# A change to a kernel

A Trainium2 kernel in raw Bass. Each change is traced through the code before it is run; then its result is given, and at the end why.

## The inputs

From the reference program:

~~~python
D_MODEL = 1024
BATCH = 1
SEQ = 256
DEPTH = 2
DEC_BATCH = 1
DEC_SEQ = 32
PAST_LEN = 128
CHUNK = 64
EPS = 1e-6
ROPE_THETA = 10000.0
NEG = -1e30
A_HEADS = 8
A_KV_HEADS = 2
A_GROUP = A_HEADS // A_KV_HEADS
A_HEAD_DIM = 64
WINDOW = 128
WIN_CHUNKS = WINDOW // CHUNK
A_SCALE = A_HEAD_DIM ** -0.5
B_HEADS = 8
B_NOPE = 64
B_ROPE = 32
B_V = 64
B_QK = B_NOPE + B_ROPE
Q_LORA = 256
KV_LORA = 128
B_SCALE = B_QK ** -0.5
Q_BLOCK = 128
MIX_WIDTH = A_HEADS * A_HEAD_DIM + B_HEADS * B_V
S0 = A_HEADS * A_HEAD_DIM
S1 = S0 + A_KV_HEADS * A_HEAD_DIM
S2 = S1 + A_KV_HEADS * A_HEAD_DIM
S3 = S2 + Q_LORA
S4 = S3 + KV_LORA
IN_WIDTH = S4 + B_ROPE
D_FF = 2816
N_EXPERTS = 8
TOP_K = 2
N_DENSE = (DEPTH + 1) // 2
N_MOE = DEPTH // 2
kernel_name = 'hybrid_swa_sink_mla_streaming_step'
~~~

The reference program's inputs, by name, type and shape:

~~~text
x_prompt: float32 [1, 256, 1024]
x_sample: float32 [1, 32, 1024]
cache_swa_k: float32 [2, 1, 128, 2, 64]
cache_swa_v: float32 [2, 1, 128, 2, 64]
cache_mla_ckv: float32 [2, 1, 128, 128]
cache_mla_krope: float32 [2, 1, 128, 32]
ln_attn: float32 [2, 1024]
w_in: float32 [2, 1024, 1184]
a_q_norm: float32 [2, 64]
a_k_norm: float32 [2, 64]
a_sinks: float32 [2, 8]
b_cq_norm: float32 [2, 256]
b_w_uq: float32 [2, 256, 768]
b_ckv_norm: float32 [2, 128]
b_w_ukv: float32 [2, 128, 1024]
b_qn_norm: float32 [2, 64]
b_qr_norm: float32 [2, 32]
b_kn_norm: float32 [2, 64]
b_kr_norm: float32 [2, 32]
w_o: float32 [2, 1024, 1024]
ln_ffn: float32 [2, 1024]
ffn_w_gate: float32 [1, 1024, 2816]
ffn_w_up: float32 [1, 1024, 2816]
ffn_w_down: float32 [1, 2816, 1024]
moe_router: float32 [1, 1024, 8]
moe_w_gate: float32 [1, 8, 1024, 2816]
moe_w_up: float32 [1, 8, 1024, 2816]
moe_w_down: float32 [1, 8, 2816, 1024]
~~~

## The kernel

This version passes the check below. Parts that the changes do not touch are left out, as marked.

~~~python
from contextlib import ExitStack
import concourse.bass as bass
from concourse import mybir
F32 = mybir.dt.float32
F32R = mybir.dt.float32r
I32 = mybir.dt.int32
U32 = mybir.dt.uint32
ALU = mybir.AluOpType
ACT = mybir.ActivationFunctionType
AX_X = mybir.AxisListType.X
P = 128
D = 1024
KD = D // P
# ... lines 14 to 20 left out
NOPE, ROPE, VD, QK = 64, 32, 64, 96
QL, KL = 256, 128
S0, S1, S2 = HEADS * HD, HEADS * HD + KVH * HD, HEADS * HD + 2 * KVH * HD
S3, S4 = S2 + QL, S2 + QL + KL
IN_W = S4 + ROPE
# ... lines 26 to 30 left out
A_SCALE, B_SCALE = HD ** -0.5, QK ** -0.5
# ... lines 32 to 42 left out
WIDTH = [min(CW, DFF - CW * c) for c in range(CHUNKS)]
KUNIT = [[2, 2, 2, 2], [2, 2, 2, 2], [2, 2, 1, 1]]
SPARE = TOK + P
DW = 2 * P
DCH = DFF // DW
RING = 6
DENSE_PAIRS, MOE_PAIRS = 3, 4
SLOT_W = 2048
ABSENT = 1000.0
CONST = {}
_at = 0
for _name, _w in (("ident", P), ("upper", P), ("ones", P), ("iota", P), ("c64", 2 * HD), ("s64", 2 * HD),
                  ("c32", 2 * ROPE), ("s32", 2 * ROPE), ("mask0", P), ("mask1a", 2 * P), ("mask1b", 2 * P),
                  ("inv_a", 13), ("inv_b", 16), ("eps", 1)):
    CONST[_name] = (_at, _w)
    _at += _w
CONST_W = _at
GAIN = {}
_at = 0
for _name, _w in (("a_q_norm", HD), ("a_k_norm", HD), ("b_cq_norm", QL), ("b_ckv_norm", KL), ("b_qn_norm", NOPE),
                  ("b_qr_norm", ROPE), ("b_kn_norm", NOPE), ("b_kr_norm", ROPE), ("a_sinks", HEADS)):
    GAIN[_name] = (_at, _w)
    _at += _w
GAIN_W = _at
# ... lines 67 to 73 stand in the diff
             ("to", 2), ("item", 5), ("wo", 2), ("item", 6), ("s", 2), ("titem", 5), ("s", 3), ("titem", 6), ("hf", 2),
             ("p", 2), ("s", 4), ("o", 2), ("p", 3), ("s", 5), ("p", 4), ("o", 3), ("o", 4), ("s", 6), ("to", 0), ("p", 5),
# ... lines 76 to 82 stand in the diff
             ("zc", 1), ("o", 1), ("p", 2), ("to", 2), ("p", 3), ("o", 2), ("o", 3), ("wo", 2), ("tq", 1), ("to", 0),
             ("item", 5), ("s", 4), ("item", 6), ("wo", 0, 0, 0), ("s", 5), ("titem", 5), ("wo", 0, 0, 1), ("wo", 0, 1, 0),
             ("titem", 6), ("p", 4), ("p", 5), ("s", 6), ("o", 5), ("s", 7), ("o", 4), ("wo", 0, 1, 1), ("p", 6), ("hf", 2),
             ("p", 7), ("ro", 2), ("o", 6), ("o", 7), ("hf", 0), ("to", 1), ("ro", 0), ("wo", 1, 0, 0), ("wo", 1, 1, 0),
             ("wo", 1, 0, 1), ("wo", 1, 1, 1), ("hf", 1), ("ro", 1)]]
ACT_ORDER = [[("n1", 2), ("n1", 0), ("tce",), ("n1", 1), ("zev", 2), ("zr", 2), ("zev", 0, 0), ("zcev", 0), ("isq", 0),
              ("ir", 0), ("tqe", 2), ("zev", 0, 1), ("tie", 0), ("isq", 1), ("zr", 0), ("e", 0), ("ir", 1), ("isq", 2),
              ("zev", 1, 0), ("pe", 0), ("ir", 2), ("zev", 1, 1), ("tie", 1), ("tqe", 0), ("zcev", 1), ("tie", 2),
              ("isq", 3), ("zr", 1), ("e", 1), ("ir", 3), ("isq", 4), ("pe", 1), ("tqe", 1), ("ir", 4), ("tie", 3),
              ("tie", 4), ("toe", 2), ("isq", 5), ("ir", 5), ("isq", 6), ("n2", 2), ("tie", 5), ("ir", 6), ("e", 2),
              ("tie", 6), ("pe", 2), ("e", 3), ("e", 4), ("pe", 3), ("pe", 4), ("e", 5), ("toe", 0), ("pe", 5), ("e", 6),
              ("e", 7), ("pe", 6), ("pe", 7), ("wh", 0), ("wh", 1), ("toe", 1), ("n2", 0), ("n2", 1), ("th", 2), ("th", 0),
              ("th", 1)],
             [("n1", 0), ("n1", 2), ("tce",), ("n1", 1), ("isq", 0), ("ir", 0), ("zev", 2), ("tie", 0), ("zr", 2),
              ("zcev", 0), ("zev", 0, 1), ("zev", 0, 0), ("tqe", 2), ("isq", 1), ("zr", 0), ("e", 0), ("ir", 1), ("isq", 2),
              ("tqe", 0), ("ir", 2), ("zev", 1, 1), ("tie", 1), ("pe", 0), ("isq", 3), ("tie", 2), ("ir", 3), ("zev", 1, 0),
              ("isq", 4), ("tie", 3), ("ir", 4), ("e", 1), ("tie", 4), ("pe", 1), ("e", 2), ("zcev", 1), ("e", 3), ("zr", 1),
# ... lines 100 to 112 stand in the diff
              ("x2", 2), ("sm", 6), ("od", 5), ("sm", 7), ("od", 4), ("wd", 0, 1), ("hfd", 2), ("top", 2), ("od", 6),
              ("x2", 0), ("od", 7), ("hfd", 0), ("wl", 0), ("top", 0), ("wl", 1), ("wd", 1, 0), ("wd", 1, 1), ("x2", 1),
              ("hfd", 1), ("top", 1)]]
IN_BANK = ("za", "wo")
OPENS = ("h", "zc", "tc", "tq", "item", "titem", "s", "p", "o", "to", "hf", "ro")
def nth(orders, *kinds):
    return [{step: n + 1 for n, step in enumerate(s_ for s_ in order if s_[0] in kinds)} for order in orders]
def in_small(step):
    return step[0] in OPENS or step in (("za", 2), ("wo", 2))
NEEDS = {g: [i for i, (kind, t) in enumerate(ITEMS) if (t == tile if kind == "q" else KEYS_OF[tile][0] <= t < KEYS_OF[tile][1])]
         for g, (typ, tile, _) in enumerate(GROUPS) if typ == "b"}
OF_TILE = {t: [g for g, (_, tile, _) in enumerate(GROUPS) if tile == t] for t in range(3)}
DENSE = [(m, i) for i in range(DCH) for m in ("gate", "up")] + [("down", c, g) for c in range(2) for g in range(6)]
def weight_plan():
    plan = []
    for layer in range(DEPTH):
        plan += [("in", layer, c, h) for c in range(2) for h in range(2)] + [("in", layer, 2, 0)]
        plan += [("uq", layer)]
        plan += [("wo", layer, c, h) for c in range(2) for h in range(2)]
        if layer == 0:
            plan += DENSE
            plan += [None] * (-len(plan) % RING)
    return plan
# ... lines 136 to 146 left out
    def put(key, what, c=0):
# ... lines 148 to 159 left out
def ffn_jobs():
    jobs = [(m, i) for i in range(DCH) for m in ("gate", "up")]
    for c in range(2):
        jobs += [("dn", c, h) for h in range(2)]
        jobs += [("tz", d) for d in range(4 * c, 4 * c + 4)]
    return jobs + [None, ("pos",)]
def build(nc, a, out, consts):
# ... lines 167 to 169 left out
    fills = [0] * RING
    for n, key in enumerate(plan):
        if key is not None:
            slot_of[key] = n % RING
            fills[n % RING] += KVH if key[0] == "wo" else 1
            ready_at[key] = 16 * fills[n % RING]
    base_fills = list(fills)
    before = {}
    for n, key in enumerate(plan):
        prev = [k for k in plan[n % RING:n:RING] if k is not None]
        if key is not None and prev:
            before[key] = prev[-1]
    last_in_slot = [[k for k in plan[s_::RING] if k is not None][-1] for s_ in range(RING)]
    EXPERT = expert_plan()
    unit = {key: u for u, key in enumerate(EXPERT)}
    MOE_EVENTS = moe_events()
    per_expert = len(EXPERT) // RING
    assert len(EXPERT) % RING == 0
    SMALL = [(s_[0], l, *s_[1:]) for l in range(DEPTH) for s_ in PE_ORDER[l] if in_small(s_)]
    BANKED = [[(s_[0], l, s_[1], c) for l in range(DEPTH) for s_ in PE_ORDER[l] if s_[0] in IN_BANK and s_[2:] == (c, 0)]
              for c in range(2)]
    FFN_JOBS = ffn_jobs()
    place = {key: ("small", n) for n, key in enumerate(SMALL)}
# ... lines 193 to 198 stand in the diff
    EXPS = nth([[s_ for s_ in order if s_[0] == "e" and GROUPS[s_[1]][1] < 2] for order in ACT_ORDER], "e")
    with ExitStack() as ctx:
        def sb(name, shape, dt=F32):
            return ctx.enter_context(nc.sbuf_tensor(name, shape, dt))
        def sem(name):
            return ctx.enter_context(nc.semaphore(name))
        ring = sb("ring", [P, RING, SLOT_W])
        cst = sb("cst", [P, CONST_W])
        gains = sb("gains", [P, DEPTH, GAIN_W])
        ln_rows = sb("ln_rows", [P, P])
        slot_mark = ln_rows
        ln_cols = sb("ln_cols", [P, 4 * KD])
        xres = sb("xres", [P, 3, D])
        ssx = sb("ssx", [P, 3])
        warm = sb("warm", [P, 2])
        tick = sb("tick", [P, 3])
        rtx = sb("rtx", [P, 3])
        rsx = sb("rsx", [P, 3])
        sinkp = sb("sinkp", [P, DEPTH, KVH])
        kc, vc, ckvc, krc = (sb("cache_" + n, [P, DEPTH, w]) for n, w in (("k", KVH * HD), ("v", KVH * HD), ("ckv", KL), ("kr", ROPE)))
        wr = sb("wr", [P, KD, NE])
        yT = sb("yT", [P, 2, 2, TOK])
        rot = {}
# ... lines 222 to 250 left out
        sq = carve("sq", IN_W)
# ... lines 252 to 258 left out
        z = carve("z", 3, IN_W)
# ... lines 260 to 314 left out
        marks = everything[:, 400:400 + 9 * 24]
        tag, pcol = marks[:, 192:201].rearrange("p (t x) -> p t x", t=3), marks[:, 201:203]
        member = marks.rearrange("p (t x) -> p t x", t=3)[:, :, 0:NE]
        def marked(t, kind):
            return marks[:, 64 * t + 32 * kind:64 * t + 32 * kind + 32]
        ps = ctx.enter_context(nc.psum_tensor("ps", [P, 8, 512], F32))
        warm_set = sem("warm_set")
        loaded_x = [sem(f"loaded_x{t}") for t in range(3)]
        sinks_ready = sem("sinks_ready")
        loaded_c = sem("loaded_c")
        loaded_ln = sem("loaded_ln")
        loaded_g = [sem(f"loaded_g{l}") for l in range(DEPTH)]
        loaded_cache = sem("loaded_cache")
        ukv_ready = sem("ukv_ready")
        w_ready = [sem(f"w_ready{i}") for i in range(RING)]
        small_full = [sem(f"small_full{i}") for i in range(3)]
        small_out = [sem(f"small_out{i}") for i in range(3)]
        bank_full = [sem(f"bank_full{i}") for i in range(2)]
        bank_out = [sem(f"bank_out{i}") for i in range(2)]
        ffn_full = [sem(f"ffn_full{i}") for i in range(4)]
        ffn_out = [sem(f"ffn_out{i}") for i in range(4)]
        ln_done = sem("ln_done")
        ln_evac = sem("ln_evac")
# ... lines 338 to 343 stand in the diff
        mean_z = sem("mean_z")
        root_z = sem("root_z")
        rows_ready = sem("rows_ready")
        squares_i = sem("squares_i")
        mean_i = sem("mean_i")
        root_i = sem("root_i")
        item_ready = sem("item_ready")
        vb_ready = sem("vb_ready")
        negmax_ready = sem("negmax_ready")
        exp_ready = sem("exp_ready")
        pair_diff = sem("pair_diff")
        pair_exp = sem("pair_exp")
        plan_ready = sem("plan_ready")
        stored = sem("stored")
        hi_ready = sem("hi_ready")
        lo_ready = sem("lo_ready")
        pair_used = sem("pair_used")
        tok_hi = sem("tok_hi")
        tok_ready = sem("tok_ready")
        dense_hi = sem("dense_hi")
        dense_act = sem("dense_act")
        pick_ready = sem("pick_ready")
        table_full = sem("table_full")
# ... lines 367 to 409 left out
        def pair(key, rows=P):
            *_, b, n = found(key)
            return ps[0:rows, b:b + n, :].rearrange("p a b -> p (a b)")
# ... lines 413 to 420 left out
        def wait_out(eng, key):
            _, emptied, i, n, *_ = found(key)
            eng.wait_ge(emptied[i], n)
        def wait_room(eng, key):
            _, emptied, i, n, *_ = found(key)
            if n > 1:
                eng.wait_ge(emptied[i], n - 1)
        def full(ins, key):
            filled, _, i, *_ = found(key)
            ins.then_inc(filled[i], 1)
        def free(ins, key):
            _, emptied, i, *_ = found(key)
            ins.then_inc(emptied[i], 1)
        def no(counts, l, step):
            return sum(len(c) for c in counts[:l]) + counts[l][step]
# ... lines 436 to 448 left out
        for n, key in enumerate(DENSE):
# ... lines 450 to 471 left out
        for u, (kind, c, h) in enumerate(EXPERT):
# ... lines 473 to 486 left out
        def _(sp):
            for t in TILES:
                src = a["x_sample"][0] if t == 2 else a["x_prompt"][0, t * P:(t + 1) * P, :]
                sp.dma_start(xres[0:ROWS[t], t, :], src).then_inc(loaded_x[t], 16)
            sp.dma_start(cst[:, :], consts).then_inc(loaded_c, 16)
            def source(key):
                kind = key[0]
                if kind == "in":
                    _, l, c, h = key
                    w = a["w_in"][l].rearrange("(k p) n -> p k n", p=P)
                    return (w[:, 4 * h:4 * h + 4, 512 * c:512 * c + 512], 4, 512) if c < 2 else (w[:, :, 1024:IN_W], 8, IN_W - 1024)
# ... lines 498 to 505 left out
            def slot_room(key):
# ... lines 507 to 510 left out
                if kind == "uq":
                    users = [("item", l, n) for n, (k_, _) in enumerate(ITEMS) if k_ == "q"]
                elif kind == "in" and rest[0] == 2:
                    users = [("zc", l, 0), ("zc", l, 1), ("za", l, 2)]
                else:
                    kind = "za" if kind == "in" else "wo"
# ... lines 517 to 522 left out
            for key in plan:
# ... lines 524 to 540 left out
                if key[0] == "uq":
                    if key[1]:
                        wait_full(sp, ("tz", KD - 1))
# ... lines 544 to 572 left out
        def _(pool):
# ... lines 574 to 584 left out
            for l in range(DEPTH):
# ... lines 586 to 602 left out
                if l == 1:
                    wait_full(pool, ("item", 1, max(i for i, (kind, _) in enumerate(ITEMS) if kind == "k")))
# ... lines 605 to 617 left out
            for t in TILES:
                r = ROWS[t]
                pool.wait_ge(xn_ready, no(ROWS_X, 1, ("x2", t)))
                pool.dma_start(sum_rows[TOFF[t]:TOFF[t] + r, :], xres[0:r, t, :]).then_inc(rows_saved, 16)
            def hold(i):
                pool.tensor_tensor(tick[:, i:i + 1], C("ident")[:, 0:1], C("ident")[:, 0:1], ALU.mult)
# ... lines 624 to 684 left out
        def _(act):
# ... lines 686 to 689 left out
            def split_hi(src, n, hi, size):
                A(hi[:, 0:size], src[:, 0:size], ACT.Copy).then_inc(hi_ready, 1)
# ... lines 692 to 705 left out
            def squares(l, t, where):
# ... lines 707 to 709 left out
                elif l == 0:
                    act.wait_ge(loaded_x[t], 16)
                    act.wait_ge(loaded_c, 16)
                else:
                    wait_out(act, ("tz", KD - 1))
                n = no(ROOTS_X, l, (where, t))
                A(xn[0:r, t, :], xres[0:r, t, :], ACT.Square, accum_out=ssx[0:r, t:t + 1]).then_inc(sumsq_x, 1)
                act.wait_ge(sumsq_x, n)
                A(rtx[0:r, t:t + 1], ssx[0:r, t:t + 1], ACT.Sqrt, bias=C("eps", r), scale=1.0 / D).then_inc(root_x, 1)
            def z_free(l, t):
                n = TILES.index(t)
                if n or l:
                    act.wait_ge(mean_z, 3 * l + n)
                if l:
                    act.wait_ge(stored, 16 * 10)
            for l in range(DEPTH):
                for step in ACT_ORDER[l]:
                    kind, *which = step
                    if kind in ("n1", "n2"):
                        squares(l, which[0], kind)
                    elif kind == "zev" and which[0] == 2:
                        key = ("za", l, 2)
                        wait_full(act, key)
                        z_free(l, 2)
                        for j in range(4):
                            A(z[0:DEC, 2, 256 * j:256 * j + 256], pair(key)[DEC * j:DEC * j + DEC, 0:256], ACT.Copy)
                        free(A(z[0:DEC, 2, S3:IN_W], pair(key, DEC)[:, 512:512 + IN_W - S3], ACT.Copy), key)
                        wait_out(act, key)
                        A(sq[0:DEC, :], z[0:DEC, 2, :], ACT.Square).then_inc(squares_z, 1)
                    elif kind == "zev":
                        t, c = which
# ... lines 741 to 755 stand in the diff
                        act.wait_ge(mean_z, no(MEANS, l, ("z1", t)))
                        A(srz[0:r, 0:13], stz[0:r, 0:13], ACT.Sqrt, bias=C("eps", r)).then_inc(root_z, 1)
                    elif kind == "tce":
                        wait_full(act, ("tc", l))
                        pc = pair(("tc", l))
                        A(kTa[:, KOFF[2]:KOFF[2] + P], pc[:, 0:P], ACT.Copy)
                        free(A(ckvT[:, KOFF[2]:KOFF[2] + P], pc[:, P:2 * P], ACT.Copy), ("tc", l))
                    elif kind == "tqe":
                        t, = which
                        r, k0 = ROWS[t], KOFF[KT_OF_TILE[t]]
                        wait_full(act, ("tq", l, t))
                        v = pair(("tq", l, t)).rearrange("p (i c) -> p i c", c=P)
                        q = qT2[:, :].rearrange("p (i c) -> p i c", c=DEC) if t == 2 else qTa[:, :, TOFF[t]:TOFF[t] + r]
                        A(q, v[:, 0:4, 0:r], ACT.Copy)
                        A(kTa[:, k0:k0 + r], v[:, 4, 0:r], ACT.Copy)
                        A(cqT[:, :, TOFF[t]:TOFF[t] + r], v[:, 5:7, 0:r], ACT.Copy)
                        free(A(ckvT[:, k0:k0 + r], v[:, 7, 0:r], ACT.Copy), ("tq", l, t))
                    elif kind == "isq":
                        i, = which
                        what, t = ITEMS[i]
                        r = ROWS[t] if what == "q" else KROWS[t]
                        wait_full(act, ("item", l, i))
                        v = pair(("item", l, i), r)
                        if i or l:
                            act.wait_ge(mean_i, no(I_MEAN, l, ("i1", i)) - 1)
                        if what == "q":
                            A(sqb[0:r, 0:512], v[:, 0:512], ACT.Square)
                            A(sqb[0:r, 512:768], v[:, 512:768], ACT.Square).then_inc(squares_i, 1)
                        else:
                            kv = v.rearrange("p (h c) -> p h c", h=HEADS)
                            A(sqb[0:r, 0:512].rearrange("p (h c) -> p h c", h=HEADS), kv[:, :, 0:NOPE], ACT.Square)\
                                .then_inc(squares_i, 1)
                            A(vb[0:r, t, :].rearrange("p (h c) -> p h c", h=HEADS), kv[:, :, NOPE:NOPE + VD], ACT.Copy).then_inc(vb_ready, 1)
                    elif kind == "ir":
# ... lines 790 to 792 left out
                        act.wait_ge(mean_i, no(I_MEAN, l, ("i1", i)))
                        w = 16 if what == "q" else 8
                        A(sri[0:r, 0:w], sti[0:r, 0:w], ACT.Sqrt, bias=C("eps", r),
                          scale=1.0 if what == "q" else 1.0 / NOPE).then_inc(root_i, 1)
                    elif kind == "tie":
# ... lines 798 to 802 left out
                        wait_full(act, ("titem", l, i))
                        v = pair(("titem", l, i), QK).rearrange("p (h c) -> p h c", h=HEADS)[:, :, 0:r]
                        dst = qTb[0:QK, :, TOFF[t]:TOFF[t] + r] if what == "q" else kTb[0:QK, :, KOFF[t]:KOFF[t] + r]
                        free(A(dst, v, ACT.Copy), ("titem", l, i))
                    elif kind == "e":
                        g, = which
                        typ, t, _ = GROUPS[g]
                        b, scale = g % 2, A_SCALE if typ == "a" else B_SCALE
                        act.wait_ge(negmax_ready, no(MAXES, l, ("sm", g)))
# ... lines 812 to 819 left out
                        for h in range(n):
                            c0 = 512 * h if t == 2 else w * h
                            ins = A(sp_[:, b, w * h:w * h + w], src[:, c0:c0 + w], ACT.Exp, bias=nb[:, g % 4, h:h + 1],
                                    scale=scale, accum_out=rsum[:, g % 4, h:h + 1])
                        if t == 2:
                            free(ins, ("s", l, g))
                        else:
                            ins.then_inc(exp_ready, 1)
                    elif kind == "pe":
# ... lines 829 to 834 left out
                        if t < 2:
                            free(A(pT[:, b, :], pair(key), ACT.Copy), key)
                        else:
                            v = pair(key).rearrange("p (g k c) -> p g k c", g=4, k=2)[:, 0:KVH]
                            dst = pT[:, b, :].rearrange("p (g k c) -> p g k c", g=4, k=2)[:, 0:KVH]
                            A(dst[:, :, 0, :], v[:, :, 0, :], ACT.Copy)
                            free(A(dst[0:DEC, :, 1, :], v[0:DEC, :, 1, :], ACT.Copy), key)
                    elif kind == "toe":
# ... lines 843 to 845 left out
                        free(A(hT[:, :, TOFF[t]:TOFF[t] + ROWS[t]], v, ACT.Copy), ("to", l, t))
                    elif kind == "th":
                        t, = which
                        for tt in range(3):
                            wait_full(act, ("hf", 0, tt))
                        wait_out(act, ("hf", 0, t))
                        A(hT_hi[:, :, TOFF[t]:TOFF[t] + ROWS[t]], hT[:, :, TOFF[t]:TOFF[t] + ROWS[t]], ACT.Copy).then_inc(tok_hi, 1)
                    elif kind == "xd":
                        t, = which
                        r = ROWS[t]
                        act.wait_ge(xn_ready, no(ROWS_X, 1, ("x2", t)))
# ... lines 857 to 872 left out
                if l == 0:
                    def activations(i):
# ... lines 875 to 879 left out
                        free(A(sg[:, b, :, :], g, ACT.Silu), ("gate", i))
                    def act_high(i):
                        wait_out(act, ("up", i))
                        A(aT_hi[:, 2 * i:2 * i + 2, :], aa[:, i % 2, :, :], ACT.Copy).then_inc(dense_hi, 1)
                    def down_out(c):
                        for h in range(2):
                            wait_full(act, ("dn", c, h))
                            if c:
                                wait_full(act, ("tz", 2 * h + 1))
                            v = pair(("dn", c, h)).rearrange("p (f c) -> p f c", f=2)[:, :, 0:TOK]
                            free(A(yT[:, h, :, :], v, ACT.Copy), ("dn", c, h))
# ... lines 891 to 901 left out
            def tokens_high(count):
                act.wait_ge(xgT_full, count)
                A(xg_hi[:, :, :], wide(4).rearrange("p (k c) -> p k c", c=P), ACT.Copy).then_inc(xg_high, 1)
            A(warm[:, 1:2], warm[:, 0:1], ACT.Copy).then_inc(y_taken, 1)
# ... lines 906 to 908 left out
            with act.Fori(0, rounds) as r_:
                with act.Fori(0, NE) as e:
# ... lines 911 to 917 left out
                    def chunk_high(c):
                        w = WIDTH[c] // P
                        act.wait_ge(aT_full, j * CHUNKS + (c + 1))
                        A(am_hi[:, c % 2, 0:w, :], wide(4)[:, 0:w * P].rearrange("p (k c) -> p k c", k=w), ACT.Copy).then_inc(aT_high, 1)
                    def output():
                        act.wait_ge(row_moved, j + 1)
                        act.wait_ge(y_full, j + 1)
                        A(y_out[:, :], wide(6), ACT.Copy, scale=slot_gate[:, 0:1]).then_inc(y_taken, 1)
# ... lines 926 to 937 left out
        def _(dve):
# ... lines 939 to 958 left out
            def scaled_rows(l, t, where):
                r, n = ROWS[t], no(ROWS_X, l, (where, t))
                dve.wait_ge(root_x, no(ROOTS_X, l, ("n" + where[1], t)))
                link(V.reciprocal(rsx[0:r, t:t + 1], rtx[0:r, t:t + 1]))
                if (l, where) == (1, "x2"):
                    dve.wait_ge(wide_in, 16)
                    V.scalar_tensor_tensor(out=xn[0:r, t, :], in0=xres[0:r, t, :], scalar=rsx[0:r, t:t + 1], in1=ln_wide[0:r, :],
                                           op0=ALU.mult, op1=ALU.mult).then_inc(xn_ready, 1)
                    return
                V.tensor_scalar(xn[0:r, t, :], xres[0:r, t, :], rsx[0:r, t:t + 1], None, ALU.mult).then_inc(xn_ready, 1)
            def gained(key, c0, t):
# ... lines 970 to 972 left out
                free(V.tensor_tensor(hT[:, :, TOFF[t]:TOFF[t] + r], v, bc(ln_cols[:, c0:c0 + KD], r), ALU.mult), key)
            def shares(typ, g, n):
                if typ == "a":
                    link(V.tensor_tensor(den[:, g % 4, 0:n], rsum[:, g % 4, 0:n], es[:, g % 4, 0:n], ALU.add))
                    link(V.reciprocal(rden[:, g % 4, 0:n], den[:, g % 4, 0:n]))
                else:
                    link(V.reciprocal(rden[:, g % 4, 0:n], rsum[:, g % 4, 0:n]))
# ... lines 980 to 996 left out
            def add_rows(key, d):
                wait_full(dve, key)
                v = pair(key).rearrange("p (t c) -> p t c", c=P)
                V.tensor_tensor(xres[:, 0:2, d * P:(d + 1) * P], xres[:, 0:2, d * P:(d + 1) * P], v[:, 0:2, :], ALU.add)
                free(V.tensor_tensor(xres[0:DEC, 2, d * P:(d + 1) * P], xres[0:DEC, 2, d * P:(d + 1) * P],
                                     v[0:DEC, 2, :], ALU.add), key)
            def expert_tables():
# ... lines 1004 to 1007 left out
                V.tensor_scalar(slot_mark[:, :], C("iota"), ABSENT, None, ALU.add)
                link(V.tensor_tensor(prow, C("ident"), C("iota"), ALU.mult))
                link(V.reduce_sum(pcol[:, 0:1], prow, AX_X))
                for t in range(3):
                    V.tensor_scalar(tag[:, t, 1:2], pcol[:, 0:1], float(TOFF[t]), None, ALU.add)
                link(V.tensor_scalar(pcol[:, 1:2], pcol[:, 0:1], float(TOK), None, ALU.add))
            def best_two(t):
                key, r = ("ro", 1, t), ROWS[t]
                wait_full(dve, key)
                free(V.tensor_copy(lg[0:r, t, :], pair(key, r)[:, 0:NE]), key)
                wait_out(dve, key)
                link(V.max(mx8[:, t, :], lg[:, t, :]))
                link(V.max_index(idx8[:, t, :], mx8[:, t, :], lg[:, t, :]))
                V.tensor_tensor(dlt[0:r, t, 0:1], mx8[0:r, t, 1:2], mx8[0:r, t, 0:1], ALU.subtract).then_inc(pair_diff, 1)
                link(V.tensor_copy(idf[0:r, t, :], idx8[0:r, t, :]))
                iota8 = C("iota", r)[:, 0:NE]
                V.tensor_tensor(oh1[0:r, t, :], iota8, idf[0:r, t, 0:1].to_broadcast([r, NE]), ALU.is_equal)
                link(V.tensor_tensor(oh2[0:r, t, :], iota8, idf[0:r, t, 1:2].to_broadcast([r, NE]), ALU.is_equal))
                own = marked(t, 0)[0:r, NE * t:NE * t + NE]
                later = marked(t, 1)[0:r, NE * (t + 1):32].rearrange("p (q e) -> p q e", e=NE)
                V.tensor_tensor(own, oh1[0:r, t, :], oh2[0:r, t, :], ALU.add)
                V.tensor_tensor(later, bh(oh1[0:r, t, :], 3 - t), bh(oh2[0:r, t, :], 3 - t), ALU.add).then_inc(members, 1)
            for l in range(DEPTH):
                for step in DVE_ORDER[l]:
# ... lines 1032 to 1037 stand in the diff
                        if l == 0:
                            gained(("hf", l, which[0]), KD * (2 + l), which[0])
                            continue
                        t, = which
                        key, r = ("hf", l, t), ROWS[t]
                        wait_full(dve, key)
                        v = pair(key).rearrange("p (k c) -> p k c", k=KD)[:, :, 0:r]
                        free(V.tensor_copy(hT[:, :, TOFF[t]:TOFF[t] + r], v), key)
                    elif kind == "top":
                        best_two(which[0])
                    elif kind == "z1":
                        t, = which
                        r = ROWS[t]
                        dve.wait_ge(squares_z, max(no(SQUARES, l, q) for q in SQUARES[l] if q[1] == t))
                        V.reduce_sum(stz[0:r, 0:10], sq[0:r, 0:S1].rearrange("p (h w) -> p h w", w=HD), AX_X)
                        V.reduce_sum(stz[0:r, 10:11], sq[0:r, S2:S3], AX_X)
                        V.reduce_sum(stz[0:r, 11:12], sq[0:r, S3:S4], AX_X)
                        link(V.reduce_sum(stz[0:r, 12:13], sq[0:r, S4:IN_W], AX_X))
                        V.tensor_tensor(stz[0:r, 0:13], stz[0:r, 0:13], C("inv_a", r), ALU.mult).then_inc(mean_z, 1)
                    elif kind == "z2":
                        t, = which
                        r, n = ROWS[t], TILES.index(t)
                        if n == 0:
                            dve.wait_ge(rot_ready, 4 * (l + 1))
                        dve.wait_ge(root_z, no(ROOTS, l, ("zr", t)))
                        link(V.reciprocal(rsz[0:r, 0:13], srz[0:r, 0:13]))
# ... lines 1064 to 1067 left out
                        for q in SQUARES[l]:
                            if q[1] == t:
                                wait_out(dve, ("za", l, 2) if t == 2 else ("za", l, t, q[2]) if q[0] == "zev" else ("zc", l, t))
                        V.scalar_tensor_tensor(out=cqn[0:r, n % 2, :], in0=z[0:r, t, S2:S3], scalar=rsz[0:r, 10:11],
                                               in1=G("b_cq_norm", l, r), op0=ALU.mult, op1=ALU.mult)
                        V.scalar_tensor_tensor(out=ckv[0:r, t, :], in0=z[0:r, t, S3:S4], scalar=rsz[0:r, 11:12],
                                               in1=G("b_ckv_norm", l, r), op0=ALU.mult, op1=ALU.mult)
                        V.tensor_scalar(rtk[0:r, :], z[0:r, t, S4:IN_W], rsz[0:r, 12:13], None, ALU.mult)
# ... lines 1076 to 1082 left out
                    elif kind == "i1":
# ... lines 1084 to 1086 left out
                        dve.wait_ge(squares_i, no(I_SQ, l, ("isq", i)))
# ... lines 1088 to 1094 left out
                    elif kind == "i2":
# ... lines 1096 to 1098 left out
                        v = pair(("item", l, i), r)
                        dve.wait_ge(root_i, no(I_ROOT, l, ("ir", i)))
                        w = 16 if what == "q" else 8
                        link(V.reciprocal(rsi[0:r, 0:w], sri[0:r, 0:w]))
                        if i >= 2:
                            wait_full(dve, ("titem", l, i - 2))
                        dst = qkb[0:r, i % 2, :].rearrange("p (h w) -> p h w", h=HEADS)
                        nope = tmp1[0:r, 0:512].rearrange("p (h w) -> p h w", h=HEADS)
                        if what == "q":
# ... lines 1108 to 1110 left out
                            free(V.tensor_tensor(xr_, x[:, :, NOPE:QK], bc(rsi[0:r, 8:16], ROPE), ALU.mult), ("item", l, i))
                            wait_out(dve, ("item", l, i))
                            V.tensor_tensor(dst[:, :, 0:NOPE], nope, bh(G("b_qn_norm", l, r), HEADS), ALU.mult)
                            rotate(dst[:, :, NOPE:QK], rt0[0:r, :], "b_qr_norm", l, t, HEADS, tmp2[:, 0:256], tmp2[:, 256:512]).then_inc(item_ready, 1)
                        else:
                            dve.wait_ge(vb_ready, [n for n, (k_, _) in enumerate(ITEMS) if k_ == "k"].index(i) + 1 + KEYS * l)
                            x = v.rearrange("p (h w) -> p h w", h=HEADS)
                            free(V.tensor_tensor(nope, x[:, :, 0:NOPE], bc(rsi[0:r, 0:8], NOPE), ALU.mult), ("item", l, i))
                            wait_out(dve, ("item", l, i))
# ... lines 1120 to 1124 left out
                    elif kind == "sm":
# ... lines 1126 to 1137 left out
                        else:
# ... lines 1139 to 1141 left out
                            free(V.tensor_tensor(dst, src, bh(C("mask0" if t == 0 else "mask1" + typ), n), ALU.add), key)
# ... lines 1143 to 1152 left out
                    elif kind == "od":
# ... lines 1154 to 1156 left out
                        if t == 2:
# ... lines 1158 to 1161 left out
                            free(V.tensor_tensor(xn[:, 2, c0:c0 + 128].rearrange("p (g w) -> p g w", g=KVH),
# ... lines 1163 to 1166 left out
                        dve.wait_ge(exp_ready, no(EXPS, l, ("e", g)))
# ... lines 1168 to 1174 left out
                        free(ins, key)
                    elif kind == "wd" and which[0] == 2:
                        key = ("wo", l, 2)
                        wait_full(dve, key)
                        for j in range(4):
                            ins = V.tensor_tensor(xres[0:DEC, 2, 256 * j:256 * j + 256], xres[0:DEC, 2, 256 * j:256 * j + 256],
                                                  pair(key)[DEC * j:DEC * j + DEC, 0:256], ALU.add)
                        free(ins, key)
                    elif kind == "wd":
# ... lines 1184 to 1186 left out
                        free(V.tensor_tensor(xres[:, t, 512 * c:512 * c + 512], xres[:, t, 512 * c:512 * c + 512], pair(key), ALU.add), key)
                    elif kind == "set":
# ... lines 1189 to 1200 left out
                if l == 0:
                    dense_lo_part(2)
                    def activations(i):
# ... lines 1204 to 1209 left out
                        free(V.tensor_tensor(aa[:, b, :, :], sg[:, b, :, :], u, ALU.mult), ("up", i))
# ... lines 1211 to 1214 left out
                    for n in range(DENSE_PAIRS, ND):
# ... lines 1216 to 1219 left out
                        if n == DENSE.index(("down", 0, 5)) + DENSE_PAIRS:
                            for d in range(4):
                                add_rows(("tz", d), d)
                        dense_lo_part(n)
                    for d in range(4, KD):
                        add_rows(("tz", d), d)
# ... lines 1226 to 1248 left out
            link(V.reciprocal(dlt[:, :, 2:3], dlt[:, :, 2:3]))
# ... lines 1250 to 1308 left out
        def _(pe):
            mm_ = nc.tensor.matmul
            tr = nc.tensor.transpose
            seen = set()
            def weights(key):
                if key not in seen:
                    seen.add(key)
                    pe.wait_ge(w_ready[slot_of[key]], ready_at[key])
            pe.wait_ge(loaded_c, 16)
            pe.wait_ge(loaded_ln, 32)
            ident = C("ident")
            tr(ps[:, 0, 0:4 * KD], ln_rows[0:4 * KD, :], ident[0:4 * KD, 0:4 * KD]).then_inc(ln_done, 1)
            pe.wait_ge(ln_evac, 1)
            def turn(key, src, rows):
                wait_room(pe, key)
                v = pair(key)
                for k in range(KD):
                    ins = tr(v[:, k * P:k * P + rows], src[0:rows, k * P:(k + 1) * P], ident[0:rows, 0:rows])
                full(ins, key)
            def turn_back(key, src_T, src):
                wait_room(pe, key)
                wait_out(pe, src)
                v = pair(key)
                for t in range(3):
                    ins = tr(v[0:ROWS[t], t * P:(t + 1) * P], src_T[:, TOFF[t]:TOFF[t] + ROWS[t]], ident)
                full(ins, key)
# ... lines 1335 to 1341 stand in the diff
                    elif kind == "za" and which[0] == 2:
                        key = ("za", l, 2)
                        wait_out(pe, ("h", l, 2))
                        wait_room(pe, key)
                        v = pair(key)
                        for k in range(KD):
                            for j in range(4):
                                wk = ("in", l, j // 2, k // 4)
                                weights(wk)
                                mm_(v[DEC * j:DEC * j + DEC, 0:256], hT[:, k, TOFF[2]:TOK],
                                    slot(wk, 4, 512)[:, k % 4, 256 * (j % 2):256 * (j % 2) + 256], start=(k == 0), stop=(k == KD - 1))
                        wk = ("in", l, 2, 0)
                        weights(wk)
                        for k in range(KD):
                            ins = mm_(v[0:DEC, 512:512 + IN_W - S3], hT[:, k, TOFF[2]:TOK], slot(wk, 8, IN_W - S3)[:, k, :],
                                      start=(k == 0), stop=(k == KD - 1))
                        full(ins, key)
                    elif kind == "wo" and which[0] == 2:
                        key = ("wo", l, 2)
                        wait_out(pe, ("to", l, 2))
                        wait_room(pe, key)
                        for k in range(KD):
                            for j in range(4):
                                wk = ("wo", l, j // 2, k // 4)
# ... lines 1366 to 1368 left out
                        full(ins, key)
                    elif kind in ("za", "wo"):
                        t, c, q = which
                        key = (kind, l, t, c)
                        if q == 0:
                            wait_out(pe, ("h" if kind == "za" else "to", l, t))
                            wait_room(pe, key)
                        wk = ("in" if kind == "za" else "wo", l, c, q)
# ... lines 1377 to 1380 left out
                        if q == 1:
                            full(ins, key)
                    elif kind == "zc":
                        t, = which
                        key = ("zc", l, t)
# ... lines 1386 to 1389 left out
                        for k in range(KD):
                            ins = mm_(pair(key)[:, 0:IN_W - S3], hT[:, k, TOFF[t]:TOFF[t] + P], slot(wk, 8, IN_W - S3)[:, k, :],
                                      start=(k == 0), stop=(k == KD - 1))
                        full(ins, key)
                    elif kind == "tc":
                        key = ("tc", l)
                        if l == 1:
                            wait_out(pe, ("tz", KD - 1))
# ... lines 1398 to 1400 left out
                        tr(v[:, 0:P], kc[:, l, :], ident)
                        full(tr(v[:, P:2 * P], ckvc[:, l, :], ident), key)
                    elif kind == "tq":
# ... lines 1404 to 1406 left out
                        pe.wait_ge(rows_ready, no(DONE, l, ("z2", t)))
                        wait_room(pe, key)
                        v = pair(key)
                        for i in range(4):
                            tr(v[:, i * P:i * P + r], qa[0:r, b, i * P:(i + 1) * P], ident[0:r, 0:r])
                        tr(v[:, 4 * P:4 * P + r], ka[0:r, t, :], ident[0:r, 0:r])
                        for i in range(2):
                            tr(v[:, (5 + i) * P:(5 + i) * P + r], cqn[0:r, b, i * P:(i + 1) * P], ident[0:r, 0:r])
                        full(tr(v[:, 7 * P:7 * P + r], ckv[0:r, t, :], ident[0:r, 0:r]), key)
                    elif kind == "item":
                        i, = which
                        what, t = ITEMS[i]
                        key = ("item", l, i)
# ... lines 1420 to 1439 left out
                        full(ins, key)
                    elif kind == "titem":
# ... lines 1442 to 1444 left out
                        key = ("titem", l, i)
                        pe.wait_ge(item_ready, no(I_DONE, l, ("i2", i)))
                        wait_room(pe, key)
                        for h in range(HEADS):
                            ins = tr(pair(key, QK)[:, h * P:h * P + r], qkb[0:r, i % 2, h * QK:(h + 1) * QK], ident[0:r, 0:r])
                        full(ins, key)
                    elif kind == "s":
# ... lines 1452 to 1460 left out
                        for n in NEEDS.get(g, ()):
                            wait_out(pe, ("titem", l, n))
# ... lines 1463 to 1483 left out
                        full(ins, key)
                    elif kind == "p":
# ... lines 1486 to 1490 left out
                        else:
                            pe.wait_ge(exp_ready, no(EXPS, l, ("e", g)))
                        wait_room(pe, key)
                        v = pair(key)
                        if t < 2:
                            for i in range(HEADS):
                                ins = tr(v[:, i * P:(i + 1) * P], sp_[:, b, i * P:(i + 1) * P], ident)
                        else:
                            for kv in range(KVH):
                                w = (P + DEC) * kv
                                tr(v[:, 2 * P * kv:2 * P * kv + P], sp_[:, b, w:w + P], ident)
                                ins = tr(v[0:DEC, 2 * P * kv + P:2 * P * kv + 2 * P], sp_[:, b, w + P:w + P + DEC], ident)
                        full(ins, key)
                    elif kind == "o":
# ... lines 1505 to 1534 left out
                        full(ins, key)
                    elif kind == "ro":
                        t, = which
                        key, r = ("ro", l, t), ROWS[t]
                        wait_out(pe, ("hf", l, t))
# ... lines 1540 to 1542 left out
                        full(ins, key)
                    elif kind == "to":
# ... lines 1545 to 1552 left out
                        for y in range(2):
                            ins = tr(pair(key)[:, P * y:P * y + P], xn[:, 2, P * y:P * y + P], ident)
                        full(ins, key)
                for t in range(3):
                    wait_out(pe, ("hf", l, t))
                if l == 0:
                    pe.wait_ge(tok_ready, 3)
                    for n, (kind, i, *rest) in enumerate(DENSE):
                        hi, lo = w_hi[n % DENSE_PAIRS], w_lo[n % DENSE_PAIRS]
                        if kind != "down":
# ... lines 1563 to 1571 left out
                            full(ins, key)
# ... lines 1573 to 1581 left out
                        for k in range(last + 1):
                            for d in range(4):
# ... lines 1584 to 1587 left out
                                if kk == FT - 1 and d % 2 == 1:
                                    full(ins, ("dn", i, d // 2))
                        if g < 5:
                            ins.then_inc(pair_used, 1)
                        else:
                            for d in range(4 * i, 4 * i + 4):
                                turn_back(("tz", d), yT[:, d // 2 % 2, d % 2, :], ("dn", i, d // 2 % 2))
# ... lines 1595 to 1603 left out
            full(ins, key)
# ... lines 1605 to 1610 left out
            def turn_rows(count):
                pe.wait_ge(xr_full, 16 * count)
                for k in range(KD):
                    ins = tr(ps[:, 4 + k // 4, (k % 4) * P:(k % 4 + 1) * P], xr[:, k * P:(k + 1) * P], ident)
# ... lines 1615 to 1628 left out
            with pe.Fori(0, rounds) as r_:
                with pe.Fori(0, NE) as e:
# ... lines 1631 to 1645 left out
                    def turn_chunk(c):
                        pe.wait_ge(act_done, j * CHUNKS + (c + 1))
                        w = WIDTH[c] // P
                        for k in range(w):
                            ins = tr(ps[:, 4 + k // 4, (k % 4) * P:(k % 4 + 1) * P], act_m[:, k * P:(k + 1) * P], ident)
# ... lines 1651 to 1709 left out
def shape_constants():
# ... lines 1711 to 1716 left out
    put("ident", np.eye(P))
# ... lines 1718 to 1756 left out
~~~

## The check

Each version is built for the chip and then run in the instruction-level simulator with its race detector on. The run must end, and the outputs must be finite and agree with the reference within bounds. A version can fail by a data race, a semaphore race, a deadlock, NaN or inf, wrong values, a read of memory that it has not written, or a refusal by the build. The simulator fills memory that was never written with NaN and refuses most reads of bytes that still belong to an earlier tile.

## Change 1, to the kernel above

~~~diff
--- before.py
+++ after.py
@@ -67,7 +67,7 @@
 TILES = (2, 0, 1)
 ITEMS = [("k", 2), ("k", 3), ("q", 2), ("k", 0), ("q", 0), ("k", 1), ("q", 1)]
 GROUPS = [("a", 2, 0), ("b", 2, 0), ("a", 0, 0), ("b", 0, 0), ("a", 1, 0), ("a", 1, 1), ("b", 1, 0), ("b", 1, 1)]
-PE_ORDER = [[("tc",), ("h", 2), ("h", 0), ("h", 1), ("za", 0, 0, 0), ("za", 2), ("zc", 0), ("za", 0, 0, 1), ("za", 0, 1, 0),
+PE_ORDER = [[("h", 0), ("tc",), ("h", 2), ("h", 1), ("za", 0, 0, 0), ("za", 2), ("zc", 0), ("za", 0, 0, 1), ("za", 0, 1, 0),
              ("item", 0), ("za", 1, 0, 0), ("tq", 2), ("za", 0, 1, 1), ("titem", 0), ("item", 1), ("s", 0), ("item", 2),
              ("za", 1, 0, 1), ("za", 1, 1, 0), ("p", 0), ("za", 1, 1, 1), ("titem", 1), ("o", 0), ("tq", 0), ("zc", 1),
              ("titem", 2), ("item", 3), ("s", 1), ("item", 4), ("p", 1), ("tq", 1), ("o", 1), ("titem", 3), ("titem", 4),
@@ -76,7 +76,7 @@
              ("s", 7), ("wo", 0, 1, 0), ("o", 5), ("p", 6), ("wo", 0, 0, 0), ("p", 7), ("o", 6), ("o", 7), ("wo", 0, 0, 1),
              ("to", 1), ("wo", 0, 1, 1), ("wo", 1, 0, 0), ("wo", 1, 1, 0), ("wo", 1, 0, 1), ("wo", 1, 1, 1), ("hf", 0),
              ("hf", 1)],
-            [("tc",), ("h", 0), ("item", 0), ("h", 2), ("za", 0, 1, 0), ("za", 2), ("titem", 0), ("za", 0, 0, 0), ("zc", 0),
+            [("h", 0), ("tc",), ("item", 0), ("h", 2), ("za", 0, 1, 0), ("za", 2), ("titem", 0), ("za", 0, 0, 0), ("zc", 0),
              ("za", 0, 1, 1), ("za", 0, 0, 1), ("tq", 2), ("h", 1), ("item", 1), ("s", 0), ("za", 1, 0, 0), ("item", 2),
              ("za", 1, 1, 0), ("tq", 0), ("za", 1, 1, 1), ("titem", 1), ("p", 0), ("item", 3), ("titem", 2),
              ("za", 1, 0, 1), ("item", 4), ("titem", 3), ("s", 1), ("s", 2), ("o", 0), ("titem", 4), ("p", 1), ("s", 3),
@@ -100,13 +100,13 @@
               ("pe", 2), ("pe", 3), ("toe", 2), ("tqe", 1), ("n2", 2), ("toe", 0), ("isq", 5), ("ir", 5), ("isq", 6),
               ("e", 4), ("ir", 6), ("tie", 5), ("e", 5), ("tie", 6), ("pe", 4), ("pe", 5), ("xd", 2), ("e", 6), ("e", 7),
               ("pe", 6), ("n2", 0), ("pe", 7), ("xd", 0), ("wh", 0), ("toe", 1), ("wh", 1), ("n2", 1), ("xd", 1)]]
-DVE_ORDER = [[("x1", 2), ("x1", 0), ("hd", 2), ("x1", 1), ("hd", 0), ("hd", 1), ("z1", 2), ("z2", 2), ("i1", 0), ("i2", 0),
+DVE_ORDER = [[("x1", 2), ("hd", 0), ("r1", 0), ("hd", 2), ("hd", 1), ("r1", 1), ("z1", 2), ("z2", 2), ("i1", 0), ("i2", 0),
               ("z1", 0), ("sm", 0), ("i1", 1), ("z2", 0), ("i2", 1), ("i1", 2), ("i2", 2), ("od", 0), ("z1", 1), ("sm", 1),
               ("i1", 3), ("z2", 1), ("i2", 3), ("i1", 4), ("i2", 4), ("od", 1), ("i1", 5), ("i2", 5), ("wd", 2), ("i1", 6),
               ("sm", 2), ("i2", 6), ("x2", 2), ("sm", 3), ("hfd", 2), ("sm", 4), ("od", 2), ("sm", 5), ("od", 3), ("od", 4),
               ("sm", 6), ("sm", 7), ("od", 5), ("od", 6), ("od", 7), ("wl", 0), ("wd", 0, 0), ("wl", 1), ("wd", 0, 1),
               ("x2", 0), ("wd", 1, 0), ("wd", 1, 1), ("hfd", 0), ("x2", 1), ("hfd", 1), ("tl", 2), ("tl", 0), ("tl", 1)],
-             [("set",), ("x1", 0), ("x1", 2), ("hd", 0), ("x1", 1), ("hd", 2), ("i1", 0), ("i2", 0), ("z1", 2), ("z2", 2),
+             [("set",), ("hd", 0), ("x1", 2), ("r1", 0), ("hd", 2), ("r1", 1), ("i1", 0), ("i2", 0), ("z1", 2), ("z2", 2),
               ("hd", 1), ("z1", 0), ("sm", 0), ("i1", 1), ("z2", 0), ("i2", 1), ("i1", 2), ("i2", 2), ("i1", 3), ("i2", 3),
               ("i1", 4), ("sm", 1), ("i2", 4), ("sm", 2), ("od", 0), ("sm", 3), ("z1", 1), ("od", 1), ("z2", 1), ("od", 2),
               ("od", 3), ("wd", 2), ("i1", 5), ("sm", 4), ("i2", 5), ("i1", 6), ("sm", 5), ("i2", 6), ("wd", 0, 0),
@@ -193,6 +193,7 @@
     place.update({key: ("bank", n) for b in BANKED for n, key in enumerate(b)})
     place.update({key: ("ffn", n) for n, key in enumerate(FFN_JOBS)})
     SQUARES, ROOTS_X, ROWS_X = nth(ACT_ORDER, "zev", "zcev"), nth(ACT_ORDER, "n1", "n2"), nth(DVE_ORDER, "x1", "x2")
+    SCALES = nth(DVE_ORDER, "r1")
     MEANS, ROOTS, DONE = nth(DVE_ORDER, "z1"), nth(ACT_ORDER, "zr"), nth(DVE_ORDER, "z2")
     I_SQ, I_MEAN, I_ROOT, I_DONE = nth(ACT_ORDER, "isq"), nth(DVE_ORDER, "i1"), nth(ACT_ORDER, "ir"), nth(DVE_ORDER, "i2")
     MAXES, TOPS = nth(DVE_ORDER, "sm"), nth(DVE_ORDER, "top")
@@ -338,6 +339,7 @@
         rot_ready = sem("rot_ready")
         sumsq_x = sem("sumsq_x")
         root_x = sem("root_x")
+        scale_x = sem("scale_x")
         xn_ready = sem("xn_ready")
         dve_step = sem("dve_step")
         squares_z = sem("squares_z")
@@ -741,15 +743,17 @@
                         key = ("za", l, t, c)
                         wait_full(act, key)
                         z_free(l, t)
-                        A(sq[:, 512 * c:512 * c + 512], pair(key), ACT.Square).then_inc(squares_z, 1)
-                        free(A(z[:, t, 512 * c:512 * c + 512], pair(key), ACT.Copy), key)
+                        act.wait_ge(scale_x, no(SCALES, l, ("r1", t)))
+                        A(sq[:, 512 * c:512 * c + 512], pair(key), ACT.Square, scale=rsx[:, t:t + 1]).then_inc(squares_z, 1)
+                        free(A(z[:, t, 512 * c:512 * c + 512], pair(key), ACT.Copy, scale=rsx[:, t:t + 1]), key)
                     elif kind == "zcev":
                         t, = which
                         key = ("zc", l, t)
                         wait_full(act, key)
                         z_free(l, t)
-                        A(sq[:, S3:IN_W], pair(key)[:, 0:IN_W - S3], ACT.Square).then_inc(squares_z, 1)
-                        free(A(z[:, t, S3:IN_W], pair(key)[:, 0:IN_W - S3], ACT.Copy), key)
+                        act.wait_ge(scale_x, no(SCALES, l, ("r1", t)))
+                        A(sq[:, S3:IN_W], pair(key)[:, 0:IN_W - S3], ACT.Square, scale=rsx[:, t:t + 1]).then_inc(squares_z, 1)
+                        free(A(z[:, t, S3:IN_W], pair(key)[:, 0:IN_W - S3], ACT.Copy, scale=rsx[:, t:t + 1]), key)
                     elif kind == "zr":
                         t, = which
                         r = ROWS[t]
@@ -1032,6 +1036,10 @@
                     kind, *which = step
                     if kind in ("x1", "x2"):
                         scaled_rows(l, which[0], kind)
+                    elif kind == "r1":
+                        t, = which
+                        dve.wait_ge(root_x, no(ROOTS_X, l, ("n1", t)))
+                        V.reciprocal(rsx[:, t:t + 1], rtx[:, t:t + 1]).then_inc(scale_x, 1)
                     elif kind == "hd":
                         gained(("h", l, which[0]), KD * l, which[0])
                     elif kind == "hfd":
@@ -1335,7 +1343,18 @@
             for l in range(DEPTH):
                 for step in PE_ORDER[l]:
                     kind, *which = step
-                    if kind in ("h", "hf"):
+                    if kind == "h" and which[0] < 2:
+                        t, = which
+                        key = ("h", l, t)
+                        wait_room(pe, key)
+                        if l == 0:
+                            pe.wait_ge(loaded_x[t], 16)
+                        for k in range(KD):
+                            if l:
+                                wait_out(pe, ("tz", k))
+                            ins = tr(pair(key)[:, k * P:(k + 1) * P], xres[:, t, k * P:(k + 1) * P], ident)
+                        full(ins, key)
+                    elif kind in ("h", "hf"):
                         t, = which
                         pe.wait_ge(xn_ready, no(ROWS_X, l, ("x1" if kind == "h" else "x2", t)))
                         turn((kind, l, t), xn[:, t, :], ROWS[t])
~~~

### Trace

1. The diff in order.
- PE_ORDER layer 0: ("h",0) moves ahead of ("tc",) and ("h",2). Layer 1: ("h",0) moves ahead of ("tc",). This renumbers the small PSUM slots.
- DVE_ORDER: ("x1",0) and ("x1",1) disappear, ("r1",0) and ("r1",1) appear, and the "hd" steps move.
- SCALES and semaphore scale_x are new.
- zev/zcev for tiles 0 and 1: a scale_x wait, and `scale=rsx[:, t:t + 1]` on Square and Copy.
- The "r1" branch on DVE: a reciprocal from rtx into rsx.
- PE "h" for t < 2: transposes xres directly, waiting on loaded_x[t] in layer 0 and on ("tz", k) for each k in layer 1.

2. Is the arithmetic preserved? Each row of xres[:, t] was multiplied by rsx before the transpose. Now hT holds x times gain, and z is scaled on output partitions, which are token rows. ScalarE applies scale before the function, so Square(scale*x) equals the square of the scaled z. The Trainium skill (ScalarE: Activation LUTs) allows a per-partition pointer operand for scale. Tiles 0 and 1 have 128 rows, so `rsx[:, t:t + 1]` is legal and in bounds. Values agree apart from rounding.

3. Who writes rsx before ACT reads it? "r1" waits for root_x of ("n1", t) and increments scale_x on the reciprocal. Layer 0: r1 0 gives 1, r1 1 gives 2. Layer 1: 3 and 4. ACT waits for those values through `no(SCALES, ...)`. The next writer of rsx[t] is ("x2", t), which waits for the n2 root, issued on ACT after that layer's zev and itself behind a sumsq_x wait. The next writer of rtx[t] is n2 on ACT, after the scale_x wait. Both directions close.

4. Does dropping x1 0 and x1 1 upset counts? ROWS_X is recomputed from DVE_ORDER. "h" for tile 2 still uses ("x1", 2), value 1 in layer 0. The x2 users index the same table. xn[:, 0:2] no longer gets scaled rows from x1, and its "h" reader now takes xres; the remaining ACT write into xn by squares precedes root_x, which r1 waits for. Counts hold.

5. Can layer 0 deadlock? Small slots now are h0 in 0, tc in 1, h2 in 2, h1 in 0. PE h0 needs loaded_x[0] only. tc follows. h2 needs x1 2, whose root comes from ACT's first step. h1 needs h0 freed by DVE's hd 0, which sits right after x1 2. ACT runs n1 2, n1 0, tce (needs tc), n1 1. DVE's r1 0 needs n1 0, hd 2 needs h2, hd 1 needs h1, r1 1 needs n1 1. Every link resolves. In hd 0, ln_cols is covered too: PE waited for ln_evac before h0, and hd 0 waits for h0 to be full.

6. Does PE reading xres race with later adds? The "wd" adds wait for "wo" outputs, which PE issues after the h transposes. The Trainium skill (TensorE: Matmul & The Clock Gate) says matmuls start and complete in program order, so the completion of "wo" covers them. Layer 0 is clean here.

7. Entry to layer 1. The previous first small step was tc, which carries `if l == 1: wait_out(pe, ("tz", KD - 1))`. Now ("h",0) runs ahead of it. Its waits are wait_room and, before transpose k, `wait_out(pe, ("tz", k))`. The question is whether its PSUM destination is empty at k = 0.

8. FFN slots. DCH = 2816/256 = 11, so gate/up take jobs 0 to 21, dn 0 takes 22 and 23, tz 0..3 take 24..27, dn 1 takes 28 and 29, tz 4..7 take 30..33. With four ffn semaphore pairs (ffn_full has 4), the slots are tz4 in 2, tz5 in 3, tz6 in 0, tz7 in 1. A dn output is viewed as f=2 halves with TOK = 288 columns used from each; four two-bank slots cover all 8 banks of ps. The bank lookup `found` is left out, but the four two-bank slots leave no bank outside them.

9. Small slot of the layer 1 h0. Layer 0 small steps: h 3, zc 2, tc 1, tq 3, item 7, titem 7, s 8, p 8, o 8, to 3, hf 3, za 2 and wo 2 one each, total 55. So h0 of layer 1 is n = 55, slot 55 % 3 = 1. With slots at consecutive pairs this is banks 2 and 3, the ffn slot 1 where tz7 sits. Under another mapping it would still lie over some slot last filled by tz4..tz7.

10. What orders DVE's reads of those? DVE runs add_rows for d = 4..7 after its dense loop, each reading `pair(key)` columns 0..383 and then freeing. PE's tail does turn_back for d = 4..7; its room waits reach only earlier jobs (dn 1,1 for tz7). Then it enters layer 1. wait_room on h0 looks at small_out, which knows nothing of ffn slots. At k = 0 the wait is for tz0, drained long before; k = 1..3 wait for tz1..tz3, also earlier adds. So the transposes for k = 0..3 write the first bank of the pair at columns 0..511 with nothing ordering them after the read of tz7.

11. Could a different wait cover it? The printed end of the dense part has only `pair_used` and the turn_back waits. dn 1,1 out is an ACT event and does not imply DVE drained any of tz4..tz7. wait_out(tz, 7) appears only before k = 7, seven transposes too late. The semaphore for tz1 is in the same ffn slot as tz7 but at a count two fills lower, so k = 1 does not help either.

12. The consequence: TensorE writes banks that VectorE has still to read, over tz7's own columns. The Trainium skill (PSUM — Partial Sum Buffer) says a TensorE write and a VectorE access to the same bank and quadrant collide, and asks for guarding by bank. Besides the conflict, the lost tz7 values could spoil xres columns 896..1023, but the unordered pair is met first.

13. Weighing: layer 0, the scale path and the semaphore counts close. The layer 1 h0 write over undrained tz output stays open under any mapping of the left-out lookup, since tz4..tz7 all follow tz0..tz3. The race detector is expected to report it as unordered PSUM accesses. Wrong values would be the later symptom.

Verdict before the run: it fails with a data race (chance of passing: 6 in 100).

### Result

The version failed with a data race.

~~~text
PsumBankConflict: PSUM bank conflict (core 0): PE WRITE(ps) and the earlier DVE READ(ps) both use PSUM bank 4, partitions 0-31, and nothing orders them: the earlier instruction is DVE instruction #269 and engine PE is only synchronized with DVE instructions through #267.
Prior Instruction I-2548 : DVE TensorTensor out=[dt.float32@xres_set+2560:[[3072, 32], [1, 128]]] in=[dt.float32@xres_set+2560:[[3072, 32], [1, 128]], dt.float32@ps_set+2304:[[4096, 32], [1, 128]]] op=AluOpType.add  update:S[ffn_out2]++1
Current Instruction I-5583 :  PE Matmult wait:S[ffn_out0]>=7 out=[dt.float32@ps_set+2048:[[4096, 128], [1, 128]]] in=[dt.float32@cst_set:[[1566, 128], [1, 128]], dt.float32@xres_set:[[3072, 128], [1, 128]]] start_tensor_calc=True stop_tensor_calc=True is_transpose=True tile_size=(128, 128) tile_position=(0, 0) 
~~~

## Trying a fix

Step 10 found it. At bank 4, the PE write waits only for `ffn_out0` at 7, that is tz 0; DVE #269, with `ffn_out2`, reads tz 4, not the step's tz 7. PE needs the tz 7 wait before its first transpose.

~~~diff
--- before.py
+++ after.py
@@ -1350,7 +1350,7 @@
                         if l == 0:
                             pe.wait_ge(loaded_x[t], 16)
+                        else:
+                            wait_out(pe, ("tz", KD - 1))
                         for k in range(KD):
-                            if l:
-                                wait_out(pe, ("tz", k))
                             ins = tr(pair(key)[:, k * P:(k + 1) * P], xres[:, t, k * P:(k + 1) * P], ident)
                         full(ins, key)
~~~

DVE frees tz 7 after its reads of tz 4 to 6, so one wait before the loop covers every bank of the FFN outputs and every column of `xres`. PE has already issued all eight `turn_back` calls, so the earlier wait closes no cycle, and no semaphore count moves. What remains is a second fault later in layer 1, in the new step orders or in left-out lines; the printed waits show none, so passing is likely. Chance of passing: 88 in 100.

The patched version passed the check.

The run confirms that one wait for tz 7 ahead of the loop removes the conflict; the patched version was not run on a chip. It cures the fault and keeps the direct `xres` transposes. It gives up the overlap of the first seven transposes with the remaining adds, which the per-k waits allowed. A finer wait in the loop, for tz 4 at least and tz k beyond it, would likely do as well, if the slot spans banks 4 and 5.

## Why change 1 failed

Waits for the source columns of `xres` do not clear the PSUM destination. Before the change, layer 1 began with `("tc",)`, whose wait for the last drain protected every later small step. The message reports the unordered pair on one bank, and by the PSUM page that step 12 names a chip can raise `PSUM_COLLISION` there and return wrong reads. The transposes for k = 0 to 2 also cover columns 0 to 383 of the slot, so tz 4 values not yet added can be overwritten.

The trace in hindsight. The forecast of the trace was right. Steps 7, 10 and 11 decided it: the wait carried by tc now comes too late, `wait_room` is blind to the FFN slots, and the early tz waits say nothing of the last four drains.

Step 9 guessed the left-out lookup: "this is banks 2 and 3, the ffn slot 1 where tz7 sits". The reported bank belongs to the slot of tz 4. The count of 55 small steps and small slot 1 recounts correctly.

Step 12 carried the guess on: "over tz7's own columns" and "xres columns 896..1023". The reported add is on xres columns 512..639. The step 9 remark that another mapping would still meet one of tz4..tz7 kept the finding sound.

The passing run of the patched version agrees with steps 3 to 5 on the scale path and layer 0, in the simulator only.

To carry over. When a step is moved to the front of a phase whose PSUM slots are counted by other semaphores, check that it waits for the last read of every bank that it writes. A wait for the previous phase's last drain covers this when the drains finish in order, but a wait for the last drain of those banks is enough. Waits for its source data do not by themselves clear its destination bank.
